# A change to a kernel

A Trainium2 kernel in Tile for eight cores. Each change is traced through the code before it is run; then its result is given, and at the end why.

## The inputs

From the reference program:

~~~python
D_MODEL = 1024
BATCH = 1
SEQ = 512
DEPTH = 2
GRID_W = 64
CTX_LEN = 256
N_EVEN = (DEPTH + 1) // 2
N_ODD = DEPTH // 2
S5_WIDTH = D_MODEL // 2
S5_H = 16
S5_GROUPS = S5_WIDTH // S5_H
S5_P = 64
CONV_WIDTH = D_MODEL - S5_WIDTH
CONV_K = 31
IN_EVEN = S5_WIDTH + 2 * CONV_WIDTH
POOL_WINDOWS = (2, 4, 8, 16)
POOL_GROUPS = len(POOL_WINDOWS)
POOL_CH = D_MODEL // POOL_GROUPS
D_FF = 4 * D_MODEL
N_MOD = 6
EPS = 1e-6
DT_MIN = 1e-3
DT_MAX = 1e-1
LAMBDA_RE_MAX = -1e-4
kernel_name = 'hybrid_s5_conformer_pool_dit'
~~~

The reference program's inputs, by name, type and shape, before any split over the cores:

~~~text
x: bfloat16 [1, 512, 1024]
c: bfloat16 [1, 1024]
ctx: bfloat16 [1, 256, 1024]
c_ctx: bfloat16 [1024]
w_ada: bfloat16 [2, 1024, 6144]
b_ada: bfloat16 [2, 6144]
norm_mix_g: bfloat16 [2, 1024]
norm_mlp_g: bfloat16 [2, 1024]
w_in: bfloat16 [1, 1024, 1536]
w_out: bfloat16 [1, 1024, 1024]
s5_lam_re: bfloat16 [1, 2, 32, 64]
s5_lam_im: bfloat16 [1, 2, 32, 64]
s5_log_step: bfloat16 [1, 2, 32]
s5_b_re: bfloat16 [1, 2, 32, 64, 16]
s5_b_im: bfloat16 [1, 2, 32, 64, 16]
s5_c_re: bfloat16 [1, 2, 32, 16, 64]
s5_c_im: bfloat16 [1, 2, 32, 16, 64]
s5_d: bfloat16 [1, 512]
s5_w_glu: bfloat16 [1, 512, 512]
conv_w: bfloat16 [1, 31, 512]
conv_b: bfloat16 [1, 512]
conv_ln_g: bfloat16 [1, 512]
conv_ln_b: bfloat16 [1, 512]
pool_w: bfloat16 [1, 4, 256, 256]
pool_b: bfloat16 [1, 4, 256]
pool_scale: bfloat16 [1, 1024]
mlp_w1: bfloat16 [2, 1024, 4096]
mlp_w2: bfloat16 [2, 4096, 1024]
final_g: bfloat16 [1024]
~~~

## The kernel

This version passes the check below. Parts that the changes do not touch are left out, as marked.

~~~python
import math
import ml_dtypes
import numpy as np
import concourse.bass as bass
from concourse import mybir
A = mybir.AluOpType
F = mybir.ActivationFunctionType
AX = mybir.AxisListType
BF = mybir.dt.bfloat16
F32 = mybir.dt.float32
ALL = [list(range(8))]
CORES = ("core_a", "core_b", "hbm")
PI = math.pi
MAGIC = 12582912.0
TURN = 6.2831845
RSQ_C = 1.8352577676715825e-20
I32 = mybir.dt.int32
EPS = 1e-6
def input_shard_spec():
    return {
        "ctx": (None, CORES, None),
        "c": (None, CORES),
        "c_ctx": (CORES,),
        "w_ada": (None, CORES, None),
        "s5_lam_re": (None, None, CORES, None),
        "s5_lam_im": (None, None, CORES, None),
        "s5_log_step": (None, None, CORES),
        "s5_b_re": (None, None, CORES, None, None),
        "s5_b_im": (None, None, CORES, None, None),
        "s5_c_re": (None, None, CORES, None, None),
        "s5_c_im": (None, None, CORES, None, None),
        "s5_d": (None, CORES),
        "conv_w": (None, None, CORES),
        "conv_b": (None, CORES),
        "mlp_w1": (None, None, CORES),
        "mlp_w2": (None, CORES, None),
    }
def _tables():
# ... lines 39 to 41 left out
    def emb(pos):
        ang = pos.astype(np.float32)[:, None] * omega[None, :]
        return np.concatenate([np.sin(ang), np.cos(ang)], axis=-1)
    toks = np.arange(512)
    pos = np.concatenate([emb(toks // 64), emb(toks % 64)], axis=-1)
    ident = np.eye(128, dtype=np.float32)
# ... lines 48 to 52 left out
    id2 = np.tile(np.eye(64, dtype=np.float32), (2, 1))
# ... lines 54 to 63 left out
    idx = np.tile(kvn.ravel()[None], (128, 1))
# ... lines 65 to 93 left out
def kernel(tc, ins, outs):
    nc = tc.nc
    V, S, G, T = nc.vector, nc.scalar, nc.gpsimd, nc.tensor
# ... lines 97 to 106 left out
    ):
        n_alloc = [0]
        scope = [None]
        def ps(shape, dt=F32):
            return pp.tile(shape, dt, tag="ps", name="ps")
        def new(shape, dt=F32, name="t", pool=None):
            n_alloc[0] += 1
            return (pool or scope[0] or sb).tile(shape, dt, name=f"{name}_{n_alloc[0]}")
        def tt(eng, out, a, b, op):
            return eng.tensor_tensor(out=out, in0=a, in1=b, op=op)
        def stt(out, a, s, b, op0, op1):
            return V.scalar_tensor_tensor(out=out, in0=a, scalar=s, in1=b, op0=op0, op1=op1)
        def ts(eng, out, a, s1, s2, op0, op1=None):
            if op1 is None:
                return eng.tensor_scalar(out=out, in0=a, scalar1=s1, scalar2=None, op0=op0)
            return eng.tensor_scalar(out=out, in0=a, scalar1=s1, scalar2=s2, op0=op0, op1=op1)
        def act(out, in_, func, **kw):
            return S.activation(out=out, in_=in_, func=func, **kw)
        link = [None, None]
        def chained(inst):
            if link[0] is not None:
                after(inst, link[0])
            link[1] = inst
            return inst
        def chain():
            link[0] = link[1]
        def free():
            link[0] = None
        def mm(out, lhsT, rhs, start=True, stop=True):
            return chained(T.matmul(out, lhsT=lhsT, rhs=rhs, start=start, stop=stop))
        def flip(out, in_, identity):
            return chained(T.transpose(out, in_, identity))
        def bc(ap, axis, n):
            ap = ap.unsqueeze(axis)
            shape = list(ap.shape)
            shape[axis] = n
            return ap.to_broadcast(shape)
        def after(inst, dep):
            tc.add_manual_dep(
                inst.ins if hasattr(inst, "ins") else inst,
                (dep.ins if hasattr(dep, "ins") else dep).name,
                mybir.DependencyInfo(mybir.DependencyClass.Sync, mybir.DependencyReason.DATA),
            )
        def order(dep, inst):
            after(inst, dep)
            return inst
        def rsq(x, y, t):
            ts(V, y.bitcast(I32), x.bitcast(I32), 1, 0x7FFFFFFF, A.logical_shift_right, A.bitwise_xor)
            ts(V, y, y, RSQ_C, None, A.mult)
            for _ in range(2):
                tt(V, t, y, y, A.mult)
                stt(t, t, -0.5, x, A.mult, A.mult)
                stt(y, t, 1.5, y, A.add, A.mult)
        sq, aq = nc.sync, nc.scalar
        early = tc.sbuf_pool(name="early", bufs=1)
        scope[0] = early.__enter__()
        warm = new([128, 1], F32, "warm", sb)
        V.memset(warm[:], 0.0)
        act(warm[:], warm[:], F.Tanh)
        gates = {}
        paced = []
        def load(q, out, in_, gate=None):
            inst = q.dma_start(out=out, in_=in_)
            if gate is not None:
                if len(paced) >= 2:
                    after(inst, paced[-2])
                paced.append(inst)
                if gate:
                    gates.setdefault(gate, []).append(inst)
        def opened(gate, dep):
            for inst in gates.pop(gate, []):
                after(inst, dep)
        cc = new([128, 2], BF, "cc", sb)
        wada = new([128, 2, 6144], BF, "wada", sb)
        rowss = new([128, 128], BF, "rowss")
        V.memset(rowss[:], 0.0)
        hb = new([96, 1024], BF, "hb")
        tk = new([64, 1024], BF, "tk")
        pos = new([64, 1024], BF, "pos")
        hx = new([16, 1024], BF, "hx")
        ex = new([16, 1024], BF, "ex")
        rba = new([128, 128], BF, "rba", sb)
        V.memset(rba[96:128, :], 0.0)
        rbb = new([128, 128], BF, "rbb", sb)
# ... lines 191 to 197 left out
        dsk = new([16, 4], BF, "dsk")
# ... lines 199 to 205 left out
        load(aq, cc[:, 0:1], ins["c"][0].rearrange("(p o) -> p o", o=1))
        load(aq, cc[:, 1:2], ins["c_ctx"][:].rearrange("(p o) -> p o", o=1))
        load(aq, wada[:, 0, 0:2048], ins["w_ada"][0][:, 0:2048])
        load(sq, tk[:], ins["x"][0][bass.ds(pid * 64, 64)])
        load(sq, pos[:], pos_d[bass.ds(pid * 64, 64)])
        load(sq, hb[64:96, :], ins["ctx"][0])
        load(sq, big[:], big_d[:])
        load(pq_, rowss[0:4, :], ins["s5_lam_re"][0].rearrange("d (q g) p -> (d q) (g p)", q=2))
        load(pq_, rowss[32:36, :], ins["s5_lam_im"][0].rearrange("d (q g) p -> (d q) (g p)", q=2))
        load(pq_, lst[64:68, :], ins["s5_log_step"][0].rearrange("d (q g) -> (d q) g", q=2))
        load(pq_, rba[0:96, :], ins["b_ada"][:].rearrange("l (m p) -> (l m) p", p=128))
        load(pq_, rba[96:112, :], ins["norm_mix_g"][:].rearrange("l (m p) -> (l m) p", p=128))
        wv = ins["w_in"][0].rearrange("(k p) c -> p k c", p=128)
        for i, nm in enumerate(("s5_b_re", "s5_b_im")):
            load(sq, bt[:, i], ins[nm][0].rearrange("d (q g) p h -> (g p) (d q) h", q=2))
        for i, nm in enumerate(("s5_c_re", "s5_c_im")):
            load(sq, ctl[:, i, 0, :], ins[nm][0].rearrange("d g h p -> (d g h) p"))
        for h_ in range(2):
            load(sq, win[:, :, 256 * h_ : 256 * h_ + 256], wv[:, :, 256 * h_ : 256 * h_ + 256])
        for h_ in range(2, 6):
            load(sq, win[:, :, 256 * h_ : 256 * h_ + 256], wv[:, :, 256 * h_ : 256 * h_ + 256], "")
        load(sq, dsk[:], ins["s5_d"][0].rearrange("(g h) -> h g", h=16))
        cw = ins["conv_w"][0].rearrange("k c -> (k c)")
        load(sq, rbb[80:95, :], cw[0:1920].rearrange("(a p) -> a p", p=128))
        load(sq, rbb[95:96, 0:64], cw[1920:1984].unsqueeze(0))
        load(sq, rbb[72:73, 64:128], ins["conv_b"][:])
        load(sq, rbb[56:64, 64:128], ins["conv_ln_g"][0].rearrange("(m p) -> m p", p=64))
        load(sq, rbb[64:72, 64:128], ins["conv_ln_b"][0].rearrange("(m p) -> m p", p=64))
# ... lines 234 to 243 left out
        for l, c0 in ((0, 2048), (0, 4096), (1, 0), (1, 2048), (1, 4096)):
# ... lines 245 to 263 left out
        ident = big[:, 0:128]
        kvn = big[:, 128:580].rearrange("p (j k) -> p j k", j=4)
        id2 = big[:, 580:644]
# ... lines 267 to 269 left out
        selu = new([64, 4, 240], BF, "selu")
        V.memset(selu[:], 0.0)
        ones = new([128, 128], BF, "ones", sb)
        V.memset(ones[:], 1.0)
        mean_m = new([128, 64], BF, "mean_m", sb)
        V.memset(mean_m[:], 1.0 / 512)
        epsb = new([128, 1], F32, "epsb", sb)
        V.memset(epsb[:], EPS)
        hpi = new([128, 1], F32, "hpi", sb)
        V.memset(hpi[:], PI / 2)
        vb = new([128, 544], BF, "vb")
# ... lines 281 to 283 left out
        V.memset(yv[:, 7, 72:80], 0.0)
        cs = new([128, 2], BF, "cs", sb)
        tc_ = new([128, 2], F32, "tc")
        act(tc_[:], cc[:], F.Tanh, scale=0.5)
        ts(V, tc_[:], tc_[:], 0.5, 0.5, A.mult, A.add)
        tt(V, cs[:], tc_[:], cc[:], A.mult)
        p_ada = ps([128, 16, 2])
        for m in range(16):
            mm(p_ada[:, m, :], wada[:, 0, 128 * m : 128 * m + 128], cs[:])
        a1s = new([128, 32], F32, "a1s")
        V.tensor_copy(a1s[:], p_ada[:].rearrange("p m e -> p (m e)"))
        a1r = new([128, 8, 32], F32, "a1r")
        with tc.collective(replica_groups=ALL, shared_outs=[a1r[:]], sems=1) as col:
            inc = col.remote_dma_broadcast_einops(a1r[:], a1s[:], remote_sem=col.sems[0], repeat="R p f -> S p R f")
            col.wait_inc(col.sems[0], inc, acquire=[a1r[:]])
        V.tensor_copy(rowss[64:68, :].rearrange("p (g q) -> p g q", g=2), bc(lst[64:68, :], 2, 64))
        pt = ps([128, 128], BF)
# ... lines 301 to 305 left out
        tt(V, hb[0:64, :], tk[:], pos[:], A.add)
        ssq = new([96, 1], F32, "ssq")
        rr = new([96, 1], F32, "rr")
        rt = new([96, 1], F32, "rt")
        n0 = new([96, 1024], BF, "n0")
        act(n0[:], hb[:], F.Square, accum_out=ssq[:])
        ts(V, ssq[:], ssq[:], 1.0 / 1024, EPS, A.mult, A.add)
        rsq(ssq[:], rr[:], rt[:])
        for h_ in range(2):
            ts(V, n0[:, 512 * h_ : 512 * h_ + 512], hb[:, 512 * h_ : 512 * h_ + 512], rr[:], None, A.mult)
        pn = []
# ... lines 317 to 319 left out
            for k in range(4):
                c0 = 512 * h_ + 128 * k
                flip(p_[:, k], n0[:, c0 : c0 + 128], ident[0:96, 0:96])
        bada = new([128, 112], F32, "bada", sb)
        pt = ps([128, 128], BF)
        flip(pt[:], rba[:], ident)
        S.copy(bada[:], pt[:, 0:112])
        gmix = [bada[:, 96 + 8 * i : 104 + 8 * i] for i in range(2)]
        mod1 = new([128, 16, 2], F32, "mod1")
        V.tensor_reduce(
            out=mod1[:].rearrange("p m e -> p (m e)"),
            in_=a1r[:].rearrange("p r f -> p f r"),
# ... lines 332 to 346 left out
        pt = ps([128, 2, 128], BF)
# ... lines 348 to 355 left out
        pu = [ps([128, 96]) for _ in range(4)]
# ... lines 357 to 361 left out
        us = new([64, 8, 96], BF, "us")
        for m in range(4):
            S.copy(us[:, 2 * m, :], pu[m][0:64])
            V.tensor_copy(us[:, 2 * m + 1, :], pu[m][64:128])
        ur = new([64, 8, 96], BF, "ur")
        with tc.collective(replica_groups=ALL, shared_outs=[ur[:]], sems=1) as col:
            inc = col.remote_dma_broadcast_einops(ur[:], us[:], remote_sem=col.sems[0], rearrange="R p S f -> S p R f")
            col.wait_inc(col.sems[0], inc, acquire=[ur[:]])
        G.tensor_copy(selu[:, :, 112:128], id2[0:64].rearrange("p (g h) -> p g h", g=4))
        lre = new([128, 4], F32, "lre")
        ts(V, lre[:], lam[:, 0], -1e-4, None, A.min)
        lim = lam[:, 1]
# ... lines 374 to 398 left out
        r8 = new([128, 4], F32, "r8")
# ... lines 400 to 409 left out
        gel = new([128, 4], F32, "gel")
        act(gel[:], cn[:, :, 112], F.Gelu_apprx_tanh)
        decay = new([128, 4, 96], F32, "decay")
        G.tensor_copy(decay[:], bc(r8[:], 2, 96))
        G.memset(decay[:, 0:2, 0:1], 0.0)
        G.memset(decay[:, 2:4, 95:96], 0.0)
        lre_k = new([128, 4, 17], F32, "lrek")
# ... lines 417 to 447 left out
        bbh = new([128, 2, 4, 16], BF, "bbh")
# ... lines 449 to 457 left out
        def outer(eng, out, l, m, n, w):
            return tt(eng, out, bc(l, 3, w), bc(m, 2, n), A.mult)
        def first(dep, *args):
            after(outer(*args), dep)
# ... lines 462 to 466 left out
        gt = new([128, 2, 4, 9, 16], BF, "gt")
        g0 = new([128, 4, 9, 16], F32, "g0")
        g1 = new([128, 4, 9, 16], F32, "g1")
        g2 = new([128, 4, 9, 16], F32, "g2")
        g3 = new([128, 4, 9, 16], F32, "g3")
        outer(G, g0[:], lre_k[:, :, 0:9], ct[:, 0], 9, 16)
        outer(G, g1[:], lim_k[:, :, 0:9], ct[:, 1], 9, 16)
        tt(G, gt[:, 0], g0[:], g1[:], A.subtract)
        outer(G, g2[:], nlim_k[:, :, 0:9], ct[:, 0], 9, 16)
        outer(G, g3[:], lre_k[:, :, 0:9], ct[:, 1], 9, 16)
        tt(G, gt[:, 1], g2[:], g3[:], A.subtract)
        vecs = new([128, 128], F32, "vecs", sb)
        pt = ps([128, 128], BF)
        flip(pt[:], rbb[:], ident)
        S.copy(vecs[:], pt[:])
        gmlp = [vecs[:, 16 + 8 * i : 24 + 8 * i] for i in range(2)]
        pscale, pbias, fing = vecs[:, 32:40], vecs[:, 40:48], vecs[:, 48:56]
        lng, lnb, convb = vecs[64:128, 56:64], vecs[64:128, 64:72], vecs[64:128, 72:73]
        cwt = vecs[:, 80:96]
        cwh = new([128, 16], F32, "cwh")
        ts(V, cwh[:], cwt, 0.5, None, A.mult)
        cdiag = new([128, 16, 64], BF, "cdiag")
        tt(G, cdiag[:], bc(id2, 1, 16), bc(cwh[:], 2, 64), A.mult)
        chain()
        pv = ps([128, 4, 64])
        pg = ps([128, 4, 64])
        def gated(p_, o):
            for m in range(4):
                for k in range(8):
                    mm(
                        p_[:, m, :],
                        win[:, k, o + 128 * m : o + 128 * m + 128],
                        nm[:, k, 0:64],
                        start=(k == 0),
                        stop=(k == 7),
                    )
# ... lines 503 to 513 left out
        with tc.collective(replica_groups=ALL, shared_outs=[vr[:]], sems=1) as col:
            inc = col.remote_dma_broadcast_einops(vr[:], vs[:], remote_sem=col.sems[0], rearrange="R p S f -> S p R f")
            col.wait_inc(col.sems[0], inc, acquire=[vr[:]])
        chain()
        uu = new([128, 4, 128], BF, "uu")
        pu4 = ps([128, 4, 8, 12])
        urv = ur[:].rearrange("p r (c t) -> p t r c", t=8)
# ... lines 521 to 547 left out
                        )
        chain()
        kk = new([16, 4, 15, 16], BF, "kk")
        kd = new([16, 4, 16], F32, "kd")
        tt(G, kd[:], bc(ident[0:16, 0:16], 1, 4), bc(dsk[:], 2, 16), A.mult)
        for gl in range(2):
            pk = ps([16, 2, 2, 8, 16])
            r_ = slice(64 * gl, 64 * gl + 64)
# ... lines 556 to 564 left out
                            start=(i == 0),
                            stop=(i == 1),
                        )
            kkv = kk[:].rearrange("h (q g) e f -> h q g e f", q=2)
            kdv = kd[:].rearrange("h (q g) f -> h q g f", q=2)
            S.copy(kkv[:, :, gl, 0:7, :], pk[:, 0, :, 0:7, :])
            S.copy(kkv[:, :, gl, 8:15, :], pk[:, 1, :, 1:8, :])
            tt(V, kdv[:, :, gl], kdv[:, :, gl], pk[:, 0, :, 7, :], A.add)
            tt(V, kkv[:, :, gl, 7, :], kdv[:, :, gl], pk[:, 1, :, 0, :], A.add)
        xr, xi = pst[0], pst[1]
        cosr, sinr = cn[:, :, 17:113], sn[:, :, 17:113]
        r0 = new([128, 4, 96], F32, "r0")
# ... lines 577 to 595 left out
        st = new([128, 2, 4, 64], BF, "st")
        for d in range(2):
            js = slice(2 * d, 2 * d + 2)
            cs_ = slice(31, 95) if d == 0 else slice(1, 65)
            for i in range(2):
                a, b = (cosr, sinr) if i == 0 else (sinr, cosr)
                ta = r0[:, js, 0:64] if i == 0 else r2[:, js, 0:64]
                tb = r1[:, js, 0:64] if i == 0 else r3[:, js, 0:64]
                tt(V, ta, z_[:, 0, js, cs_], a[:, js, cs_], A.mult)
                tt(V, tb, z_[:, 1, js, cs_], b[:, js, cs_], A.mult)
                tt(V, st[:, i, js, :], ta, tb, A.subtract if i == 0 else A.add)
        vrf = vr[:].rearrange("p r t -> p (r t)")
        S.copy(vb[0:64, 15:527], vrf)
        S.copy(vb[64:128, 14:526], vrf)
        hi, lo = slice(64, 128), slice(0, 64)
        lnh = new([128, 16], F32, "lnh", sb)
        ts(V, lnh[hi, 0:8], lng, 0.5, None, A.mult)
# ... lines 613 to 618 left out
        def pads(r_):
            V.tensor_copy(yv[r_, 1:8, 0:8], yv[r_, 0:7, 64:72])
            return V.tensor_copy(yv[r_, 0:7, 72:80], yv[r_, 1:8, 8:16])
        pads(hi)
        cat = new([128, 8, 80], BF, "cat", sb)
        cat2 = new([128, 8, 80], BF, "cat2", sb)
        def to_tokens(r_):
            with tc.collective(replica_groups=ALL, shared_outs=[cat[r_]], sems=1) as col:
                inc = col.remote_dma_broadcast_einops(
                    cat[r_], yv[r_], remote_sem=col.sems[0], rearrange="R p S f -> S p R f"
                )
                col.wait_inc(col.sems[0], inc, acquire=[cat[r_]])
# ... lines 631 to 636 left out
            o = 16 * (7 - t)
            pmt_last = mm(pmt[:], selu[0:16, 0, o : o + 128], kkf[:, :, 16 * t : 16 * t + 128], start=(t == 0), stop=(t == 7))
        S.copy(mt[:], pmt[:])
        free()
        link[0] = pmt_last
        ya = new([128, 4, 64], BF, "ya")
        for gl in range(2):
            py = ps([128, 2, 64])
# ... lines 645 to 656 left out
                            stop=(d == 1 and i == 1),
                        )
            act(ya[:].rearrange("p (q g) c -> p q g c", q=2)[:, :, gl, :], py[:], F.Gelu_apprx_tanh)
        free()
        pyb = ps([64, 8, 64])
        for t in range(8):
            tr = 7 - t
            for g in range(4):
                mm(pyb[:, t, :], selb[:, tr, 64 * g : 64 * g + 64], ya[:, g, :], start=(g == 0), stop=(g == 3))
        for half in range(2):
            src = pyb[:].rearrange("p t (s c) -> p s c t", s=8)[:, 4 * half : 4 * half + 4]
            dst = yv[lo, 4 * half : 4 * half + 4, 8:72].rearrange("p s (c t) -> p s c t", t=8)
            if half == 0:
                S.copy(dst, src)
            else:
                V.tensor_copy(dst, src)
        opened("s5", pads(lo))
        to_tokens(lo)
        p_a2 = ps([128, 80])
        for m in range(80):
            l, mcol = (0, 2048 + 128 * m) if m < 32 else (1, 128 * (m - 32))
            mm(p_a2[:, m : m + 1], wada[:, l, mcol : mcol + 128], cs[:, 0:1])
        a2s = new([128, 80], F32, "a2s", sb)
        S.copy(a2s[:], p_a2[:])
        a2r = new([128, 8, 80], F32, "a2r", sb)
        with tc.collective(replica_groups=ALL, shared_outs=[a2r[:]], sems=1) as col:
            inc = col.remote_dma_broadcast_einops(a2r[:], a2s[:], remote_sem=col.sems[0], repeat="R p f -> S p R f")
            col.wait_inc(col.sems[0], inc, acquire=[a2r[:]])
        tt(V, hx[:], hx[:], ex[:], A.add)
        hT = new([128, 8, 80], F32, "hT", sb)
        for k2 in range(2):
            ph = ps([128, 4, 80])
            for k in range(4):
                c0 = 128 * (4 * k2 + k)
                mm(ph[:, k, :], hb[:, c0 : c0 + 128], halo, stop=False)
                mm(ph[:, k, :], hx[:, c0 : c0 + 128], halo2, start=False)
            S.copy(hT[:, 4 * k2 : 4 * k2 + 4], ph[:])
        pm = ps([128, 80])
        for r in range(8):
            mm(pm[hi, :], mean_m[hi, 0:64], cat[hi, r, :], start=(r == 0), stop=(r == 7))
        xc = new([128, 8, 80], F32, "xc", sb)
        tt(V, xc[hi], cat[hi], bc(pm[hi, :], 1, 8), A.subtract)
        xsq = new([128, 8, 80], BF, "xsq", sb)
        act(xsq[hi], xc[hi], F.Square)
        pm2 = ps([128, 80])
        for r in range(8):
            mm(pm2[hi, :], mean_m[hi, 0:64], xsq[hi, r, :], start=(r == 0), stop=(r == 7))
        var = new([128, 80], F32, "var", sb)
        rstd = new([128, 80], F32, "rstd", sb)
        rtmp = new([128, 80], F32, "rtmp", sb)
        ts(V, var[hi], pm2[hi, :], EPS, None, A.add)
        rsq(var[hi], rstd[hi], rtmp[hi])
        xl = new([128, 8, 80], BF, "xl", sb)
        tl = new([128, 8, 80], BF, "tl", sb)
        for h_ in range(2):
# ... lines 712 to 724 left out
        early.__exit__(None, None, None)
        late = tc.sbuf_pool(name="late", bufs=1, reuse_waits="tile")
        scope[0] = late.__enter__()
        mod = new([128, 80], F32, "mod", sb)
        V.tensor_reduce(out=mod[:], in_=a2r[:].rearrange("p r f -> p f r"), axis=AX.X, op=A.add)
        tt(V, mod[:], mod[:], bada[:, 16:96], A.add)
        gate1 = [mod[:, 0:8], mod[:, 48:56]]
        gate2 = [mod[:, 24:32], mod[:, 72:80]]
        shm = [mod[:, 8:16], mod[:, 56:64]]
        scm = [mod[:, 16:24], mod[:, 64:72]]
        sc1l1 = mod[:, 40:48]
        gs, b1 = [], []
        for l in range(2):
            g_ = new([128, 8], F32, "gs", sb)
            stt(g_[:], scm[l], 1.0, gmlp[l], A.add, A.mult)
            gs.append(g_)
            sb16 = new([128, 8], BF, "shm", sb)
            V.tensor_copy(sb16[:], shm[l])
            b1.append((sb16, new([128, 4], F32, "b1", sb)))
        gsp = new([128, 8], F32, "gsp", sb)
        stt(gsp[:], sc1l1, 1.0, gmix[1], A.add, A.mult)
        gps = new([128, 8], F32, "gps", sb)
        tt(V, gps[:], gate1[1], pscale, A.mult)
        gpb = new([128, 8], F32, "gpb", sb)
        tt(V, gpb[:], gps[:], pbias, A.mult)
        def bias1(l):
            sb16, bl = b1[l]
            pb1 = ps([128, 4])
            for f in range(4):
                for k in range(8):
                    mm(pb1[:, f : f + 1], w1[l][:, k, 128 * f : 128 * f + 128], sb16[:, k : k + 1], start=(k == 0), stop=(k == 7))
            V.tensor_copy(bl[:], pb1[:])
        bias1(0)
        yh = new([64, 8, 80], BF, "yh")
        ts(V, yh[:], cat[lo], 0.5, None, A.mult)
        pgl = ps([128, 4, 80])
# ... lines 761 to 763 left out
        tg = new([64, 8, 80], BF, "tg")
        tgv = tg[:].rearrange("p (m e) t -> p m e t", e=2)
        act(tgv[:, :, 0, :], pgl[0:64], F.Tanh, scale=0.5)
        act(tgv[:, :, 1, :], pgl[64:128], F.Tanh, scale=0.5)
        cat2_done = stt(cat2[lo], tg[:], 1.0, yh[:], A.add, A.mult)
        root0 = new([64, 2], F32, "root0")
        act(root0[:, 0:1], tg[:, 7, 79:80], F.Sqrt, scale=0.0)
        h1 = new([128, 8, 80], F32, "h1")
        hg1 = new([128, 8, 64], BF, "hg1")
        sq1 = new([128, 8, 64], BF, "sq1")
        p_st = ps([128, 64])
        for k in range(8):
            po = ps([128, 80])
            for r in range(8):
                mm(po[:], wout[:, r, 128 * k : 128 * k + 128], cat2[:, r, :], start=(r == 0), stop=(r == 7))
            h1_done = stt(h1[:, k, :], po[:], gate1[0][:, k : k + 1], hT[:, k, :], A.mult, A.add)
            act(sq1[:, k, :], h1[:, k, 8:72], F.Square)
            mm(p_st[:], ones[:], sq1[:, k, :], start=(k == 0), stop=(k == 7))
            act(hg1[:, k, :], h1[:, k, 8:72], F.Copy, scale=gs[0][:, k : k + 1])
        def root(p_):
            r_ = new([128, 64], F32, "rms")
            act(r_[:], p_[:], F.Sqrt, scale=1.0 / 1024, bias=epsb[:])
            V.reciprocal(r_[:], r_[:])
            return r_
        def mlp(l, hg, cuts, r_, width, pad, done, mid=None):
            bl = b1[l][1]
            na = [scope[0].tile([128, 8, b - a, 64], BF, name=f"na{l}{a}") for a, b in cuts]
# ... lines 791 to 803 left out
            hid = scope[0].tile([128, 4, 512], BF, name="hid")
            raf = ra[:].rearrange("p r t -> p (r t)")
            where = {k: (p, k - a) for p, (a, b) in enumerate(cuts) for k in range(a, b)}
            for a, b in ((0, 2), (2, 4), (4, 8)) if cuts[0][1] == 2 else cuts:
                if b == 8 and mid:
                    mid()
                for f in range(4):
# ... lines 811 to 820 left out
                    if b == 8:
                        rs = scope[0].tile([128, 512], F32, name="rs", bufs=2)
                        tt(V, rs[:], ph_[f][:], raf, A.mult)
                        rl = scope[0].tile([128, 512], BF, name="rl", bufs=2)
# ... lines 825 to 828 left out
            for p, (a, b) in enumerate(outs_):
                n = b - a
                src.append(
                    scope[0]
                    .tile([128, 640 * n], BF, name=f"psrc{p}")[:, 0 : 8 * n * width]
                    .rearrange("p (r k t) -> p r k t", r=8, k=n)
                )
                rcv.append(
                    scope[0]
                    .tile([128, 640 * n], BF, name=f"prcv{p}")[:, 0 : 8 * n * width]
                    .rearrange("p (r f) -> p r f", r=8)
                )
            def add_up(p):
                a, b = outs_[p]
                pq = ps([128, b - a, width])
                for r in range(8):
                    mm(pq[:].rearrange("p k t -> p (k t)"), ident, rcv[p][:, r], start=(r == 0), stop=(r == 7))
                for k in range(a, b):
                    done(k, pq[:, k - a, :])
# ... lines 848 to 883 left out
                add_up(p)
        h1b = new([128, 8, 64], F32, "h1b")
        def prepare():
            tt(V, h1b[:], h1[:, :, 8:72], bc(gpb[:], 2, 64), A.add)
            bias1(1)
            dgs = new([128, 8, 128], BF, "dgs")
            gps_row = new([128, 1024], BF, "gps_row")
            for k in range(8):
                order(cat2_done, ts(V, dgs[:, k, :], ident, gps[:, k : k + 1], None, A.mult))
            for h_ in range(2):
                prw = ps([128, 4, 128])
                for k in range(4):
                    mm(prw[:, k, :], ones[:], dgs[:, 4 * h_ + k, :])
                S.copy(gps_row[:, 512 * h_ : 512 * h_ + 512], prw[:].rearrange("p k c -> p (k c)"))
            for k in range(8):
                c0 = 256 * (k // 2)
                order(h1_done, stt(poolw[:, k], poolw[:, k], gsp[:, k : k + 1], gps_row[:, c0 : c0 + 256], A.mult, A.mult))
            for k in range(8):
                order(h1_done, ts(V, w1[1][:, k], w1[1][:, k], gs[1][:, k : k + 1], None, A.mult))
        h2h = new([128, 8, 80], BF, "h2h")
        h2b = new([128, 8, 64], F32, "h2b")
        sq2 = new([128, 8, 80], BF, "sq2")
        rest = []
        second_last = []
        def second(k, sum_):
            second_last[:] = [stt(h2h[:, k, :], sum_, gate2[0][:, k : k + 1], h1[:, k, :], A.mult, A.add)]
            act(sq2[:, k, :], h2h[:, k, :], F.Square)
            rest.append((k, sum_))
# ... lines 912 to 914 left out
        p_s2 = ps([80, 1])
        ppl = [ps([80, 2, 256]) for _ in range(2)]
        for k in range(8):
            mm(ppl[k // 4][:, (k // 2) % 2], h2h[:, k, :], poolw[:, k, :], start=(k % 2 == 0), stop=(k % 2 == 1))
            mm(p_s2[:], sq2[:, k, :], ones[:, 0:1], start=(k == 0), stop=(k == 7))
        rp = new([80, 1], F32, "rp")
        act(rp[:], p_s2[:], F.Sqrt, scale=1.0 / 1024, bias=epsb[0:80])
        V.reciprocal(rp[:], rp[:])
        qs = new([80, 4, 256], BF, "qs")
        S.mul(qs[:, 0:2], ppl[0][:], rp[:])
        ts(V, qs[:, 2:4], ppl[1][:], rp[:], None, A.mult)
        h3 = new([128, 8, 64], F32, "h3")
        h3h = new([128, 8, 64], BF, "h3h")
        sq3 = new([128, 8, 64], BF, "sq3")
        p_s3 = ps([128, 64])
# ... lines 930 to 937 left out
        for h_ in range(2):
            ks = slice(4 * h_, 4 * h_ + 4)
            act(sq3[:, ks], h3h[:, ks], F.Square)
            for k in range(4 * h_, 4 * h_ + 4):
                mm(p_s3[:], ones[:], sq3[:, k, :], start=(k == 0), stop=(k == 7))
        for ks, pq in adds:
            order(h3_done, tt(V, h3[:, ks], pq[:], h2b[:, ks], A.add))
        h4 = new([128, 8, 64], F32, "h4")
        hf = new([128, 8, 64], BF, "hf")
        sqf = new([128, 8, 64], BF, "sqf")
        def last(k, sum_):
            stt(h4[:, k, :], sum_, gate2[1][:, k : k + 1], h3[:, k, :], A.mult, A.add)
            act(sqf[:, k, :], h4[:, k, :], F.Square)
            ts(V, hf[:, k, :], h4[:, k, :], fing[:, k : k + 1], None, A.mult)
        mlp(1, h3h, [(0, 4), (4, 8)], root(p_s3), 64, 0, last)
        pfr = ps([64, 1])
        for k in range(8):
            mm(pfr[:], sqf[:, k, :], ones[:, 0:1], start=(k == 0), stop=(k == 7))
        rf = new([64, 1], F32, "rf")
        act(rf[:], pfr[:], F.Sqrt, scale=1.0 / 1024, bias=epsb[0:64])
        V.reciprocal(rf[:], rf[:])
        os_ = [new([64, 512], BF, "os") for _ in range(2)]
        og = [new([64, 8, 512], BF, "og") for _ in range(2)]
        with tc.collective(replica_groups=ALL, shared_outs=[og[0][:], og[1][:]], sems=2) as col:
# ... lines 962 to 977 left out
~~~

## The check

Each version is built for the chip and then run in the instruction-level simulator with its race detector on. The run must end, and the outputs must be finite and agree with the reference within bounds. A version can fail by a data race, a semaphore race, a deadlock, NaN or inf, wrong values, a read of memory that it has not written, or a refusal by the build. The simulator fills memory that was never written with NaN and refuses most reads of bytes that still belong to an earlier tile. Tile gives a tile its slot at its first write; tiles of one tag take their slots in the order in which the code first writes them, while other ready work may be reordered; a deadlock over slots is found when the kernel is built. The race detector takes semaphore waits and drains, with what follows from them, as order. Queue order serves between TensorE's matmuls and transposes, except in the row-tile case below; on another engine it does not order a compute instruction's write after an earlier compute instruction's read, whatever the distance. It also counts as data races, when nothing orders them, two engines on one PSUM bank and 32-partition quadrant, reads included; two matmuls from different row tiles of one tiling mode into one bank and quadrant; and two Pool instructions in which different Q7 cores both read or both write the same 16 partitions, the cores being counted from each operand's start partition. A wait on an engine's compute instruction covers its earlier compute instructions. Most reads of SBUF or PSUM bytes last written under another tensor's name are refused, padding included.

## Change 1, to the kernel above

~~~diff
--- before.py
+++ after.py
@@ -13,8 +13,6 @@
 PI = math.pi
 MAGIC = 12582912.0
 TURN = 6.2831845
-RSQ_C = 1.8352577676715825e-20
-I32 = mybir.dt.int32
 EPS = 1e-6
 def input_shard_spec():
     return {
@@ -150,13 +148,11 @@
         def order(dep, inst):
             after(inst, dep)
             return inst
-        def rsq(x, y, t):
-            ts(V, y.bitcast(I32), x.bitcast(I32), 1, 0x7FFFFFFF, A.logical_shift_right, A.bitwise_xor)
-            ts(V, y, y, RSQ_C, None, A.mult)
-            for _ in range(2):
-                tt(V, t, y, y, A.mult)
-                stt(t, t, -0.5, x, A.mult, A.mult)
-                stt(y, t, 1.5, y, A.add, A.mult)
+        minus_half = sb.tile([128, 1], F32, name="minus_half")
+        V.memset(minus_half[:], -0.5)
+        def rsq(out, mean_sq):
+            ts(V, out, mean_sq, EPS, None, A.add)
+            return tt(G, out, out, minus_half[out.base_partition() : out.base_partition() + out.shape[0], 0:1].to_broadcast(out.shape), A.pow)
         sq, aq = nc.sync, nc.scalar
         early = tc.sbuf_pool(name="early", bufs=1)
         scope[0] = early.__enter__()
@@ -165,8 +161,10 @@
         act(warm[:], warm[:], F.Tanh)
         gates = {}
         paced = []
+        last_load = []
         def load(q, out, in_, gate=None):
             inst = q.dma_start(out=out, in_=in_)
+            last_load[:] = [inst]
             if gate is not None:
                 if len(paced) >= 2:
                     after(inst, paced[-2])
@@ -206,6 +204,9 @@
         load(aq, cc[:, 0:1], ins["c"][0].rearrange("(p o) -> p o", o=1))
         load(aq, cc[:, 1:2], ins["c_ctx"][:].rearrange("(p o) -> p o", o=1))
         load(aq, wada[:, 0, 0:2048], ins["w_ada"][0][:, 0:2048])
+        cw = ins["conv_w"][0].rearrange("k c -> (k c)")
+        load(aq, rba[112:127, :], cw[0:1920].rearrange("(a p) -> a p", p=128))
+        load(aq, rba[127:128, 0:64], cw[1920:1984].unsqueeze(0))
         load(sq, tk[:], ins["x"][0][bass.ds(pid * 64, 64)])
         load(sq, pos[:], pos_d[bass.ds(pid * 64, 64)])
         load(sq, hb[64:96, :], ins["ctx"][0])
@@ -215,6 +216,7 @@
         load(pq_, lst[64:68, :], ins["s5_log_step"][0].rearrange("d (q g) -> (d q) g", q=2))
         load(pq_, rba[0:96, :], ins["b_ada"][:].rearrange("l (m p) -> (l m) p", p=128))
         load(pq_, rba[96:112, :], ins["norm_mix_g"][:].rearrange("l (m p) -> (l m) p", p=128))
+        win_first = []
         wv = ins["w_in"][0].rearrange("(k p) c -> p k c", p=128)
         for i, nm in enumerate(("s5_b_re", "s5_b_im")):
             load(sq, bt[:, i], ins[nm][0].rearrange("d (q g) p h -> (g p) (d q) h", q=2))
@@ -222,12 +224,10 @@
             load(sq, ctl[:, i, 0, :], ins[nm][0].rearrange("d g h p -> (d g h) p"))
         for h_ in range(2):
             load(sq, win[:, :, 256 * h_ : 256 * h_ + 256], wv[:, :, 256 * h_ : 256 * h_ + 256])
+            win_first.append(last_load[0])
         for h_ in range(2, 6):
             load(sq, win[:, :, 256 * h_ : 256 * h_ + 256], wv[:, :, 256 * h_ : 256 * h_ + 256], "")
         load(sq, dsk[:], ins["s5_d"][0].rearrange("(g h) -> h g", h=16))
-        cw = ins["conv_w"][0].rearrange("k c -> (k c)")
-        load(sq, rbb[80:95, :], cw[0:1920].rearrange("(a p) -> a p", p=128))
-        load(sq, rbb[95:96, 0:64], cw[1920:1984].unsqueeze(0))
         load(sq, rbb[72:73, 64:128], ins["conv_b"][:])
         load(sq, rbb[56:64, 64:128], ins["conv_ln_g"][0].rearrange("(m p) -> m p", p=64))
         load(sq, rbb[64:72, 64:128], ins["conv_ln_b"][0].rearrange("(m p) -> m p", p=64))
@@ -271,10 +271,10 @@
         V.memset(selu[:], 0.0)
         ones = new([128, 128], BF, "ones", sb)
         V.memset(ones[:], 1.0)
+        inv = new([128, 128], BF, "inv", sb)
+        V.memset(inv[:], 1.0 / 1024)
         mean_m = new([128, 64], BF, "mean_m", sb)
         V.memset(mean_m[:], 1.0 / 512)
-        epsb = new([128, 1], F32, "epsb", sb)
-        V.memset(epsb[:], EPS)
         hpi = new([128, 1], F32, "hpi", sb)
         V.memset(hpi[:], PI / 2)
         vb = new([128, 544], BF, "vb")
@@ -284,14 +284,15 @@
         V.memset(yv[:, 7, 72:80], 0.0)
         cs = new([128, 2], BF, "cs", sb)
         tc_ = new([128, 2], F32, "tc")
-        act(tc_[:], cc[:], F.Tanh, scale=0.5)
+        tanh_done = act(tc_[:], cc[:], F.Tanh, scale=0.5)
         ts(V, tc_[:], tc_[:], 0.5, 0.5, A.mult, A.add)
         tt(V, cs[:], tc_[:], cc[:], A.mult)
         p_ada = ps([128, 16, 2])
         for m in range(16):
             mm(p_ada[:, m, :], wada[:, 0, 128 * m : 128 * m + 128], cs[:])
         a1s = new([128, 32], F32, "a1s")
-        V.tensor_copy(a1s[:], p_ada[:].rearrange("p m e -> p (m e)"))
+        ada_sent = V.tensor_copy(a1s[:], p_ada[:].rearrange("p m e -> p (m e)"))
+        after(win_first[0], ada_sent)
         a1r = new([128, 8, 32], F32, "a1r")
         with tc.collective(replica_groups=ALL, shared_outs=[a1r[:]], sems=1) as col:
             inc = col.remote_dma_broadcast_einops(a1r[:], a1s[:], remote_sem=col.sems[0], repeat="R p f -> S p R f")
@@ -306,11 +307,9 @@
         tt(V, hb[0:64, :], tk[:], pos[:], A.add)
         ssq = new([96, 1], F32, "ssq")
         rr = new([96, 1], F32, "rr")
-        rt = new([96, 1], F32, "rt")
         n0 = new([96, 1024], BF, "n0")
-        act(n0[:], hb[:], F.Square, accum_out=ssq[:])
-        ts(V, ssq[:], ssq[:], 1.0 / 1024, EPS, A.mult, A.add)
-        rsq(ssq[:], rr[:], rt[:])
+        order(tanh_done, act(n0[:], hb[:], F.Square, scale=1.0 / 32, accum_out=ssq[:]))
+        rsq(rr[:], ssq[:])
         for h_ in range(2):
             ts(V, n0[:, 512 * h_ : 512 * h_ + 512], hb[:, 512 * h_ : 512 * h_ + 512], rr[:], None, A.mult)
         pn = []
@@ -320,11 +319,17 @@
             for k in range(4):
                 c0 = 512 * h_ + 128 * k
                 flip(p_[:, k], n0[:, c0 : c0 + 128], ident[0:96, 0:96])
-        bada = new([128, 112], F32, "bada", sb)
+        bada = new([128, 128], F32, "bada", sb)
         pt = ps([128, 128], BF)
         flip(pt[:], rba[:], ident)
-        S.copy(bada[:], pt[:, 0:112])
+        S.copy(bada[:], pt[:])
         gmix = [bada[:, 96 + 8 * i : 104 + 8 * i] for i in range(2)]
+        cwh = new([128, 16], F32, "cwh")
+        ts(V, cwh[:], bada[:, 112:128], 0.5, None, A.mult)
+        cdiag = new([128, 16, 64], BF, "cdiag")
+        order(ada_sent, tt(G, cdiag[:], bc(id2, 1, 16), bc(cwh[:], 2, 64), A.mult))
+        kd = new([16, 4, 16], BF, "kd")
+        order(ada_sent, tt(G, kd[:], bc(ident[0:16, 0:16], 1, 4), bc(dsk[:], 2, 16), A.mult))
         mod1 = new([128, 16, 2], F32, "mod1")
         V.tensor_reduce(
             out=mod1[:].rearrange("p m e -> p (m e)"),
@@ -362,12 +367,12 @@
         us = new([64, 8, 96], BF, "us")
         for m in range(4):
             S.copy(us[:, 2 * m, :], pu[m][0:64])
-            V.tensor_copy(us[:, 2 * m + 1, :], pu[m][64:128])
+            us_done = V.tensor_copy(us[:, 2 * m + 1, :], pu[m][64:128])
         ur = new([64, 8, 96], BF, "ur")
         with tc.collective(replica_groups=ALL, shared_outs=[ur[:]], sems=1) as col:
             inc = col.remote_dma_broadcast_einops(ur[:], us[:], remote_sem=col.sems[0], rearrange="R p S f -> S p R f")
             col.wait_inc(col.sems[0], inc, acquire=[ur[:]])
-        G.tensor_copy(selu[:, :, 112:128], id2[0:64].rearrange("p (g h) -> p g h", g=4))
+        order(ada_sent, G.tensor_copy(selu[:, :, 112:128], id2[0:64].rearrange("p (g h) -> p g h", g=4)))
         lre = new([128, 4], F32, "lre")
         ts(V, lre[:], lam[:, 0], -1e-4, None, A.min)
         lim = lam[:, 1]
@@ -410,7 +415,7 @@
         gel = new([128, 4], F32, "gel")
         act(gel[:], cn[:, :, 112], F.Gelu_apprx_tanh)
         decay = new([128, 4, 96], F32, "decay")
-        G.tensor_copy(decay[:], bc(r8[:], 2, 96))
+        order(ada_sent, G.tensor_copy(decay[:], bc(r8[:], 2, 96)))
         G.memset(decay[:, 0:2, 0:1], 0.0)
         G.memset(decay[:, 2:4, 95:96], 0.0)
         lre_k = new([128, 4, 17], F32, "lrek")
@@ -471,10 +476,9 @@
         g3 = new([128, 4, 9, 16], F32, "g3")
         outer(G, g0[:], lre_k[:, :, 0:9], ct[:, 0], 9, 16)
         outer(G, g1[:], lim_k[:, :, 0:9], ct[:, 1], 9, 16)
-        tt(G, gt[:, 0], g0[:], g1[:], A.subtract)
+        order(us_done, tt(G, gt[:, 0], g0[:], g1[:], A.subtract))
         outer(G, g2[:], nlim_k[:, :, 0:9], ct[:, 0], 9, 16)
         outer(G, g3[:], lre_k[:, :, 0:9], ct[:, 1], 9, 16)
-        tt(G, gt[:, 1], g2[:], g3[:], A.subtract)
         vecs = new([128, 128], F32, "vecs", sb)
         pt = ps([128, 128], BF)
         flip(pt[:], rbb[:], ident)
@@ -482,11 +486,6 @@
         gmlp = [vecs[:, 16 + 8 * i : 24 + 8 * i] for i in range(2)]
         pscale, pbias, fing = vecs[:, 32:40], vecs[:, 40:48], vecs[:, 48:56]
         lng, lnb, convb = vecs[64:128, 56:64], vecs[64:128, 64:72], vecs[64:128, 72:73]
-        cwt = vecs[:, 80:96]
-        cwh = new([128, 16], F32, "cwh")
-        ts(V, cwh[:], cwt, 0.5, None, A.mult)
-        cdiag = new([128, 16, 64], BF, "cdiag")
-        tt(G, cdiag[:], bc(id2, 1, 16), bc(cwh[:], 2, 64), A.mult)
         chain()
         pv = ps([128, 4, 64])
         pg = ps([128, 4, 64])
@@ -514,6 +513,7 @@
         with tc.collective(replica_groups=ALL, shared_outs=[vr[:]], sems=1) as col:
             inc = col.remote_dma_broadcast_einops(vr[:], vs[:], remote_sem=col.sems[0], rearrange="R p S f -> S p R f")
             col.wait_inc(col.sems[0], inc, acquire=[vr[:]])
+        order(v_done, tt(G, gt[:, 1], g2[:], g3[:], A.subtract))
         chain()
         uu = new([128, 4, 128], BF, "uu")
         pu4 = ps([128, 4, 8, 12])
@@ -548,8 +548,6 @@
                         )
         chain()
         kk = new([16, 4, 15, 16], BF, "kk")
-        kd = new([16, 4, 16], F32, "kd")
-        tt(G, kd[:], bc(ident[0:16, 0:16], 1, 4), bc(dsk[:], 2, 16), A.mult)
         for gl in range(2):
             pk = ps([16, 2, 2, 8, 16])
             r_ = slice(64 * gl, 64 * gl + 64)
@@ -565,12 +563,18 @@
                             start=(i == 0),
                             stop=(i == 1),
                         )
+            pc = ps([16, 2, 16])
+            for q in range(2):
+                mm(pc[:, q], ident[0:16, 0:16], kd[:, 2 * q + gl, :], start=True, stop=False)
+                for d in range(2):
+                    j = 2 * d + q
+                    o = 8 if d == 0 else 0
+                    for i in range(2):
+                        mm(pc[:, q], bbh[r_, i, j, :], gt[r_, i, j, o, :], start=False, stop=(d == 1 and i == 1))
             kkv = kk[:].rearrange("h (q g) e f -> h q g e f", q=2)
-            kdv = kd[:].rearrange("h (q g) f -> h q g f", q=2)
             S.copy(kkv[:, :, gl, 0:7, :], pk[:, 0, :, 0:7, :])
             S.copy(kkv[:, :, gl, 8:15, :], pk[:, 1, :, 1:8, :])
-            tt(V, kdv[:, :, gl], kdv[:, :, gl], pk[:, 0, :, 7, :], A.add)
-            tt(V, kkv[:, :, gl, 7, :], kdv[:, :, gl], pk[:, 1, :, 0, :], A.add)
+            S.copy(kkv[:, :, gl, 7, :], pc[:])
         xr, xi = pst[0], pst[1]
         cosr, sinr = cn[:, :, 17:113], sn[:, :, 17:113]
         r0 = new([128, 4, 96], F32, "r0")
@@ -603,10 +607,10 @@
                 tb = r1[:, js, 0:64] if i == 0 else r3[:, js, 0:64]
                 tt(V, ta, z_[:, 0, js, cs_], a[:, js, cs_], A.mult)
                 tt(V, tb, z_[:, 1, js, cs_], b[:, js, cs_], A.mult)
-                tt(V, st[:, i, js, :], ta, tb, A.subtract if i == 0 else A.add)
+                st_done = tt(V, st[:, i, js, :], ta, tb, A.subtract if i == 0 else A.add)
         vrf = vr[:].rearrange("p r t -> p (r t)")
         S.copy(vb[0:64, 15:527], vrf)
-        S.copy(vb[64:128, 14:526], vrf)
+        G.tensor_copy(vb[64:128, 14:526], vrf)
         hi, lo = slice(64, 128), slice(0, 64)
         lnh = new([128, 16], F32, "lnh", sb)
         ts(V, lnh[hi, 0:8], lng, 0.5, None, A.mult)
@@ -637,8 +641,22 @@
             o = 16 * (7 - t)
             pmt_last = mm(pmt[:], selu[0:16, 0, o : o + 128], kkf[:, :, 16 * t : 16 * t + 128], start=(t == 0), stop=(t == 7))
         S.copy(mt[:], pmt[:])
-        free()
-        link[0] = pmt_last
+        chain()
+        a2r = [new([128, 8, n], F32, f"a2r{i}", sb) for i, n in enumerate((32, 48))]
+        a2s = [new([128, n], F32, f"a2s{i}", sb) for i, n in enumerate((32, 48))]
+        def ada2(l):
+            n = 48 if l else 32
+            p_ = ps([128, n])
+            for m in range(n):
+                c0 = 128 * m + (0 if l else 2048)
+                mm(p_[:, m : m + 1], wada[:, l, c0 : c0 + 128], cs[:, 0:1])
+            S.copy(a2s[l][:], p_[:])
+            with tc.collective(replica_groups=ALL, shared_outs=[a2r[l][:]], sems=1) as col:
+                inc = col.remote_dma_broadcast_einops(
+                    a2r[l][:], a2s[l][:], remote_sem=col.sems[0], repeat="R p f -> S p R f"
+                )
+                col.wait_inc(col.sems[0], inc, acquire=[a2r[l][:]])
+        ada2(0)
         ya = new([128, 4, 64], BF, "ya")
         for gl in range(2):
             py = ps([128, 2, 64])
@@ -657,12 +675,24 @@
                             stop=(d == 1 and i == 1),
                         )
             act(ya[:].rearrange("p (q g) c -> p q g c", q=2)[:, :, gl, :], py[:], F.Gelu_apprx_tanh)
-        free()
+        chain()
+        pm = ps([128, 80])
+        for r in range(8):
+            mm(pm[hi, :], mean_m[hi, 0:64], cat[hi, r, :], start=(r == 0), stop=(r == 7))
+        chain()
         pyb = ps([64, 8, 64])
         for t in range(8):
             tr = 7 - t
             for g in range(4):
                 mm(pyb[:, t, :], selb[:, tr, 64 * g : 64 * g + 64], ya[:, g, :], start=(g == 0), stop=(g == 3))
+        chain()
+        xc = new([128, 8, 80], F32, "xc", sb)
+        tt(V, xc[hi], cat[hi], bc(pm[hi, :], 1, 8), A.subtract)
+        xsq = new([128, 8, 80], BF, "xsq", sb)
+        act(xsq[hi], xc[hi], F.Square)
+        pm2 = ps([128, 80])
+        for r in range(8):
+            mm(pm2[hi, :], mean_m[hi, 0:64], xsq[hi, r, :], start=(r == 0), stop=(r == 7))
         for half in range(2):
             src = pyb[:].rearrange("p t (s c) -> p s c t", s=8)[:, 4 * half : 4 * half + 4]
             dst = yv[lo, 4 * half : 4 * half + 4, 8:72].rearrange("p s (c t) -> p s c t", t=8)
@@ -672,17 +702,10 @@
                 V.tensor_copy(dst, src)
         opened("s5", pads(lo))
         to_tokens(lo)
-        p_a2 = ps([128, 80])
-        for m in range(80):
-            l, mcol = (0, 2048 + 128 * m) if m < 32 else (1, 128 * (m - 32))
-            mm(p_a2[:, m : m + 1], wada[:, l, mcol : mcol + 128], cs[:, 0:1])
-        a2s = new([128, 80], F32, "a2s", sb)
-        S.copy(a2s[:], p_a2[:])
-        a2r = new([128, 8, 80], F32, "a2r", sb)
-        with tc.collective(replica_groups=ALL, shared_outs=[a2r[:]], sems=1) as col:
-            inc = col.remote_dma_broadcast_einops(a2r[:], a2s[:], remote_sem=col.sems[0], repeat="R p f -> S p R f")
-            col.wait_inc(col.sems[0], inc, acquire=[a2r[:]])
-        tt(V, hx[:], hx[:], ex[:], A.add)
+        chain()
+        ada2(1)
+        chain()
+        order(st_done, tt(V, hx[:], hx[:], ex[:], A.add))
         hT = new([128, 8, 80], F32, "hT", sb)
         for k2 in range(2):
             ph = ps([128, 4, 80])
@@ -691,21 +714,8 @@
                 mm(ph[:, k, :], hb[:, c0 : c0 + 128], halo, stop=False)
                 mm(ph[:, k, :], hx[:, c0 : c0 + 128], halo2, start=False)
             S.copy(hT[:, 4 * k2 : 4 * k2 + 4], ph[:])
-        pm = ps([128, 80])
-        for r in range(8):
-            mm(pm[hi, :], mean_m[hi, 0:64], cat[hi, r, :], start=(r == 0), stop=(r == 7))
-        xc = new([128, 8, 80], F32, "xc", sb)
-        tt(V, xc[hi], cat[hi], bc(pm[hi, :], 1, 8), A.subtract)
-        xsq = new([128, 8, 80], BF, "xsq", sb)
-        act(xsq[hi], xc[hi], F.Square)
-        pm2 = ps([128, 80])
-        for r in range(8):
-            mm(pm2[hi, :], mean_m[hi, 0:64], xsq[hi, r, :], start=(r == 0), stop=(r == 7))
-        var = new([128, 80], F32, "var", sb)
         rstd = new([128, 80], F32, "rstd", sb)
-        rtmp = new([128, 80], F32, "rtmp", sb)
-        ts(V, var[hi], pm2[hi, :], EPS, None, A.add)
-        rsq(var[hi], rstd[hi], rtmp[hi])
+        rsq(rstd[hi], pm2[hi, :])
         xl = new([128, 8, 80], BF, "xl", sb)
         tl = new([128, 8, 80], BF, "tl", sb)
         for h_ in range(2):
@@ -725,28 +735,27 @@
         early.__exit__(None, None, None)
         late = tc.sbuf_pool(name="late", bufs=1, reuse_waits="tile")
         scope[0] = late.__enter__()
-        mod = new([128, 80], F32, "mod", sb)
-        V.tensor_reduce(out=mod[:], in_=a2r[:].rearrange("p r f -> p f r"), axis=AX.X, op=A.add)
-        tt(V, mod[:], mod[:], bada[:, 16:96], A.add)
-        gate1 = [mod[:, 0:8], mod[:, 48:56]]
-        gate2 = [mod[:, 24:32], mod[:, 72:80]]
-        shm = [mod[:, 8:16], mod[:, 56:64]]
-        scm = [mod[:, 16:24], mod[:, 64:72]]
-        sc1l1 = mod[:, 40:48]
+        mods = [new([128, n], F32, "mod", sb) for n in (32, 48)]
+        def reduce(l):
+            V.tensor_reduce(out=mods[l][:], in_=a2r[l][:].rearrange("p r f -> p f r"), axis=AX.X, op=A.add)
+            tt(V, mods[l][:], mods[l][:], bada[:, 16:48] if l == 0 else bada[:, 48:96], A.add)
+        gate1 = [mods[0][:, 0:8], mods[1][:, 16:24]]
+        gate2 = [mods[0][:, 24:32], mods[1][:, 40:48]]
+        shm = [mods[0][:, 8:16], mods[1][:, 24:32]]
+        scm = [mods[0][:, 16:24], mods[1][:, 32:40]]
+        sc1l1 = mods[1][:, 8:16]
         gs, b1 = [], []
         for l in range(2):
-            g_ = new([128, 8], F32, "gs", sb)
-            stt(g_[:], scm[l], 1.0, gmlp[l], A.add, A.mult)
-            gs.append(g_)
-            sb16 = new([128, 8], BF, "shm", sb)
-            V.tensor_copy(sb16[:], shm[l])
-            b1.append((sb16, new([128, 4], F32, "b1", sb)))
+            gs.append(new([128, 8], F32, "gs", sb))
+            b1.append((new([128, 8], BF, "shm", sb), new([128, 4], F32, "b1", sb)))
         gsp = new([128, 8], F32, "gsp", sb)
-        stt(gsp[:], sc1l1, 1.0, gmix[1], A.add, A.mult)
         gps = new([128, 8], F32, "gps", sb)
-        tt(V, gps[:], gate1[1], pscale, A.mult)
         gpb = new([128, 8], F32, "gpb", sb)
-        tt(V, gpb[:], gps[:], pbias, A.mult)
+        def vectors(l):
+            reduce(l)
+            stt(gs[l][:], scm[l], 1.0, gmlp[l], A.add, A.mult)
+            V.tensor_copy(b1[l][0][:], shm[l])
+        vectors(0)
         def bias1(l):
             sb16, bl = b1[l]
             pb1 = ps([128, 4])
@@ -754,7 +763,6 @@
                 for k in range(8):
                     mm(pb1[:, f : f + 1], w1[l][:, k, 128 * f : 128 * f + 128], sb16[:, k : k + 1], start=(k == 0), stop=(k == 7))
             V.tensor_copy(bl[:], pb1[:])
-        bias1(0)
         yh = new([64, 8, 80], BF, "yh")
         ts(V, yh[:], cat[lo], 0.5, None, A.mult)
         pgl = ps([128, 4, 80])
@@ -766,8 +774,6 @@
         act(tgv[:, :, 0, :], pgl[0:64], F.Tanh, scale=0.5)
         act(tgv[:, :, 1, :], pgl[64:128], F.Tanh, scale=0.5)
         cat2_done = stt(cat2[lo], tg[:], 1.0, yh[:], A.add, A.mult)
-        root0 = new([64, 2], F32, "root0")
-        act(root0[:, 0:1], tg[:, 7, 79:80], F.Sqrt, scale=0.0)
         h1 = new([128, 8, 80], F32, "h1")
         hg1 = new([128, 8, 64], BF, "hg1")
         sq1 = new([128, 8, 64], BF, "sq1")
@@ -778,12 +784,13 @@
                 mm(po[:], wout[:, r, 128 * k : 128 * k + 128], cat2[:, r, :], start=(r == 0), stop=(r == 7))
             h1_done = stt(h1[:, k, :], po[:], gate1[0][:, k : k + 1], hT[:, k, :], A.mult, A.add)
             act(sq1[:, k, :], h1[:, k, 8:72], F.Square)
-            mm(p_st[:], ones[:], sq1[:, k, :], start=(k == 0), stop=(k == 7))
+            mm(p_st[:], inv[:], sq1[:, k, :], start=(k == 0), stop=(k == 7))
             act(hg1[:, k, :], h1[:, k, 8:72], F.Copy, scale=gs[0][:, k : k + 1])
+        free()
+        bias1(0)
         def root(p_):
             r_ = new([128, 64], F32, "rms")
-            act(r_[:], p_[:], F.Sqrt, scale=1.0 / 1024, bias=epsb[:])
-            V.reciprocal(r_[:], r_[:])
+            rsq(r_[:], p_[:])
             return r_
         def mlp(l, hg, cuts, r_, width, pad, done, mid=None):
             bl = b1[l][1]
@@ -884,12 +891,16 @@
                 add_up(p)
         h1b = new([128, 8, 64], F32, "h1b")
         def prepare():
-            tt(V, h1b[:], h1[:, :, 8:72], bc(gpb[:], 2, 64), A.add)
+            vectors(1)
+            stt(gsp[:], sc1l1, 1.0, gmix[1], A.add, A.mult)
+            tt(V, gps[:], gate1[1], pscale, A.mult)
+            tt(V, gpb[:], gps[:], pbias, A.mult)
+            order(h1_done, tt(V, h1b[:], h1[:, :, 8:72], bc(gpb[:], 2, 64), A.add))
             bias1(1)
             dgs = new([128, 8, 128], BF, "dgs")
             gps_row = new([128, 1024], BF, "gps_row")
             for k in range(8):
-                order(cat2_done, ts(V, dgs[:, k, :], ident, gps[:, k : k + 1], None, A.mult))
+                order(h1_done, ts(V, dgs[:, k, :], ident, gps[:, k : k + 1], None, A.mult))
             for h_ in range(2):
                 prw = ps([128, 4, 128])
                 for k in range(4):
@@ -916,10 +927,9 @@
         ppl = [ps([80, 2, 256]) for _ in range(2)]
         for k in range(8):
             mm(ppl[k // 4][:, (k // 2) % 2], h2h[:, k, :], poolw[:, k, :], start=(k % 2 == 0), stop=(k % 2 == 1))
-            mm(p_s2[:], sq2[:, k, :], ones[:, 0:1], start=(k == 0), stop=(k == 7))
+            mm(p_s2[:], sq2[:, k, :], inv[:, 0:1], start=(k == 0), stop=(k == 7))
         rp = new([80, 1], F32, "rp")
-        act(rp[:], p_s2[:], F.Sqrt, scale=1.0 / 1024, bias=epsb[0:80])
-        V.reciprocal(rp[:], rp[:])
+        rsq(rp[:], p_s2[:])
         qs = new([80, 4, 256], BF, "qs")
         S.mul(qs[:, 0:2], ppl[0][:], rp[:])
         ts(V, qs[:, 2:4], ppl[1][:], rp[:], None, A.mult)
@@ -939,7 +949,7 @@
             ks = slice(4 * h_, 4 * h_ + 4)
             act(sq3[:, ks], h3h[:, ks], F.Square)
             for k in range(4 * h_, 4 * h_ + 4):
-                mm(p_s3[:], ones[:], sq3[:, k, :], start=(k == 0), stop=(k == 7))
+                mm(p_s3[:], inv[:], sq3[:, k, :], start=(k == 0), stop=(k == 7))
         for ks, pq in adds:
             order(h3_done, tt(V, h3[:, ks], pq[:], h2b[:, ks], A.add))
         h4 = new([128, 8, 64], F32, "h4")
@@ -952,10 +962,9 @@
         mlp(1, h3h, [(0, 4), (4, 8)], root(p_s3), 64, 0, last)
         pfr = ps([64, 1])
         for k in range(8):
-            mm(pfr[:], sqf[:, k, :], ones[:, 0:1], start=(k == 0), stop=(k == 7))
+            mm(pfr[:], sqf[:, k, :], inv[:, 0:1], start=(k == 0), stop=(k == 7))
         rf = new([64, 1], F32, "rf")
-        act(rf[:], pfr[:], F.Sqrt, scale=1.0 / 1024, bias=epsb[0:64])
-        V.reciprocal(rf[:], rf[:])
+        rsq(rf[:], pfr[:])
         os_ = [new([64, 512], BF, "os") for _ in range(2)]
         og = [new([64, 8, 512], BF, "og") for _ in range(2)]
         with tc.collective(replica_groups=ALL, shared_outs=[og[0][:], og[1][:]], sems=2) as col:
~~~

### Trace

1. Hunks in order.
 - `RSQ_C` and `I32` go. `rsq` becomes a V add of EPS followed by an in-place Pool `pow` with `minus_half`.
 - `last_load` and `win_first` are added. The conv taps move from `rbb[80:96]` to `rba[112:128]`.
 - `inv` replaces `ones` in the norm sums, and `epsb` goes.
 - `win_first[0]` waits for `ada_sent`. The n0 square takes scale 1/32 and waits for `tanh_done`.
 - `bada` grows to 128 columns. `cwh`, `cdiag` and `kd` (now BF) move up.
 - Several Pool operations gain `order`. `gt[:, 1]` moves behind the vr collective.
 - `pc` replaces the V additions into `kd`.
 - The second vb copy moves from S to G.
 - `a2r` splits into 32 and 48 columns (`ada2`). pm, xc and pm2 move up.
 - `mods`, `vectors` and `bias1` move. The Sqrt roots become `rsq`.

2. `rsq` arithmetic. For n0, (x/32)² summed is Σx²/1024, and adding EPS and raising to −0.5 gives the old value. For p_st, p_s2, p_s3 and pfr, `inv` holds 1/1024, exact in bf16, so the scale is already in the sum. `rsq(rstd[hi], pm2[hi, :])` uses the mean from `mean_m`. V reads PSUM and writes SBUF; Pool sees only SBUF, as the Trainium skill's PSUM page requires. For rstd, base 64 with 64 rows selects `minus_half[64:128]`, which is written by `V.memset`. Values agree.

3. Conv taps. `V.memset(rba[96:128, :], 0.0)` precedes the loads. Rows 112..126 are full and row 127 has columns 0:64, so the remainder stays zero. After the flip, `bada[:, 112:128]` holds what `vecs[:, 80:96]` held. Does the rbb flip now read unwritten rows 80:96? Row 95, columns 64:128, never had a load, so an unseen fill already reached it; the exact fill is in left-out lines. `vecs[:, 80:96]` has no printed reader left.

4. `after(win_first[0], ada_sent)`: can this be a cycle? `ada_sent` needs p_ada, which needs `wada[:, 0, 0:2048]` and cc, both loaded on aq. No printed predecessor of it reads win. The sq loads behind win may be delayed, but p_ada does not need them. Closed for the printed lines.

5. `pc`, gl=0 and q=0: ident rows 0:16 with kd start the group, then four products with `bbh[0:64]` finish it. q=1 starts again and clears bits only, when q=0 is complete. For gl=1, the kd product uses rows 0:16 and the others rows 64:128, in one bank and quadrant. Is this a clash of row tiles? K=16 takes a 32-row tile and K=64 a 64-row tile, which are not two tiles of one tiling mode, so the stated rule does not reach it. Output is [16, 2, 16] and matches `kkv[:, :, gl, 7, :]`. Indices 8 (d=0) and 0 (d=1) must match the slices for pk positions 7 and 0; those lines are left out.

6. PSUM slots and chains. `ada2(0)` comes after pmt, then py, pm, pyb, pm2, `ada2(1)` and ph. pm is released by xc, pyb by its two copies, pm2 by the V add. No printed consumer needs a later allocation first. pm needs `cat[hi]`, whose source is the conv part before it. The gate of the later wada loads is left out, so no cycle through "s5" can be claimed.

7. Mod vectors. `mods[0]` is 32 wide and takes `bada[:, 16:48]`; `mods[1]` takes 48:96. The old slice 48:56 becomes `mods[1][:, 16:24]`, 72:80 becomes 40:48, and 40:48 becomes 8:16. `vectors(1)` runs in `prepare` before gps, gpb and `bias1(1)` read it. Consistent.

8. Pool operands that start at partition 64. There are two: `rsq(rstd[hi], ...)` and `G.tensor_copy(vb[64:128, 14:526], vrf)`. Counted from each operand's start, the copy reads vr 0:64 with cores 0..3 and writes partitions 64..127 with cores 0..3: core 0 writes 64..79, core 3 writes 112..127. The other printed Pool operations start at 0, so their core 4 writes 64..79 and core 7 writes 112..127.

9. Is rstd ordered behind them? Its V add waits on pm2, which sits on TensorE behind py, pk and the conv products, and those waited on gt, cdiag and vb. Later `rsq` calls wait on data that follow from rstd. Closed by `rsq(rstd[hi], pm2[hi, :])`.

10. Is the vb copy ordered behind `order(v_done, tt(G, gt[:, 1], g2[:], g3[:], A.subtract))`? That subtraction waits for `v_done` and writes gt partitions 0..127; core 4 writes 64..79. The copy's inputs are vr (the collective's `wait_inc`) and the early V memset of vb. The vr exchange follows from vs, not from `gt[:, 1]`; the two run side by side. Among the readers of `gt[:, 1]` are PE products (pk, pc), whose result goes to `S.copy` into kk. The old second copy stood on S, behind those; the new one is on Pool and takes no S tick. `S.copy(vb[0:64, 15:527], vrf)` writes other partitions, so it adds no dependency.

11. Does Pool queue order close it? The Trainium skill's GPSIMD page says consecutive Pool instructions are not a barrier between the Q7 cores: a core starts N+1 when its own share of N is done. So core 0 may write 64..79 for vb while core 4 writes 64..79 for gt. The check counts different cores writing the same 16 partitions as a race. Left-out lines might contain a Pool wait that follows from pk; no printed line supplies one.

12. Weighing. Arithmetic, slices, PSUM order and slots close on the printed lines. The vb copy remains: it shifts from cores 0..3 onto partitions 64..127 with no printed wait behind `gt[:, 1]`. A data race is the expected first failure; the remaining doubt is an unseen ordering in the left-out lines.

Verdict before the run: it fails with a data race (chance of passing: 37 in 100).

### Result

The version passed the check.

## Why change 1 passed

A near version was refused by the build:

~~~text
AssertionError: tensor_scalar on nc.gpsimd: op0=add and op1=pow must each be one of bypass, add, subtract, mult, max, min, is_equal, is_gt, is_ge, is_le, is_lt, the Pool engine's TENSOR_SCALAR op set (neuron-cc: NCC_IXCG966 "Instruction engine check failed (Pool)"; a bit-vector op pair is a Vector-engine-only form there, NCC_IBIR766). not_equal and the bit-vector ops run on nc.vector.tensor_scalar; divide, pow, mod and abs_max on neither engine's tensor_scalar
~~~

From that version to this one:

~~~diff
--- before.py
+++ after.py
@@ -149,6 +149,9 @@
             after(inst, dep)
             return inst
+        minus_half = sb.tile([128, 1], F32, name="minus_half")
+        V.memset(minus_half[:], -0.5)
         def rsq(out, mean_sq):
-            return G.tensor_scalar(out=out, in0=mean_sq, scalar1=EPS, scalar2=-0.5, op0=A.add, op1=A.pow)
+            ts(V, out, mean_sq, EPS, None, A.add)
+            return tt(G, out, out, minus_half[out.base_partition() : out.base_partition() + out.shape[0], 0:1].to_broadcast(out.shape), A.pow)
         sq, aq = nc.sync, nc.scalar
         early = tc.sbuf_pool(name="early", bufs=1)
~~~

The place most exposed is the new `rsq`, which moves the inverse root to Pool. Two lines keep it legal. `ts(V, out, mean_sq, EPS, None, A.add)` does the addition on Vector, which may read PSUM inputs such as `pm2[hi, :]` and `p_s2[:]`. Then `tt(G, out, out, minus_half[...], A.pow)` gives Pool only SBUF operands and one `pow` in its tensor_tensor form, which the passing build accepted.

The near version fused both into `G.tensor_scalar(... op0=A.add, op1=A.pow)`. The message rejects exactly that: `pow` is not in Pool's TENSOR_SCALAR op set, and it adds that neither engine's tensor_scalar takes it. The deciding rule comes from the message, and it concerns that instruction form, not `pow` on Pool as such.

With a PSUM `mean_sq`, the near line would also have given Pool a PSUM operand, which the Trainium skill's PSUM page forbids. That refusal was not run.

`minus_half` is filled by `V.memset` and sliced from `out.base_partition()`, so the rows match for `rstd[hi]` too. The values hold: scale 1/32 squared, `inv` at 1/1024 or, for `pm2`, `mean_m` at 1/512 supplies the mean.

The pass reports no race at the moved `G.tensor_copy(vb[64:128, 14:526], vrf)`. The printed lines do not identify what orders it against `gt[:, 1]`.

On a chip. No chip run of this version is shown, and a pass in the simulator leaves that open.

The trace in hindsight. Steps 10 to 12 went wrong in their conclusions: step 10's "the two run side by side" and step 11's "core 0 may write 64..79 for vb while core 4 writes 64..79 for gt" do not follow from the printed lines. Step 11 says "no printed line supplies one" and step 12 turns that into an expected race. Showing that the printed lines carry no wait does not show that the two Pool instructions are unordered, and the run found no race. The core count in step 8 for the copy is sound. Its "other printed Pool operations start at 0, so their core 4 writes 64..79" is too wide: `selu` and `rf` cover 64 partitions and `kd` 16, so none of them reaches core 4, and `rr` (96) and `rp` (80) stop short of core 7.

Step 2 looked at the real risk and left half of it open. It checked arithmetic and PSUM access for `rsq`, but never asked whether Pool takes `pow` in the form written. The printed `tt` helper shows `eng.tensor_tensor` with one op, separate from the `ts` addition on V. That split was the question to settle.

The second-fault concern about `rstd[hi]` in step 9 was closed there, and the pass agrees.

To carry over. When arithmetic moves to Pool, check the op against the set of the exact instruction form (tensor_scalar or tensor_tensor) and check that no operand is in PSUM. For a Pool operand that starts above partition 0, treat an ordering not found in print as open, not as a proven race.
